# A change to a kernel

A Trainium2 kernel in Tile for eight cores. Each change is traced through the code before it is run; then its result is given, and at the end why.

## The inputs

From the reference program:

~~~python
D_MODEL = 1024
BATCH = 1
SEQ = 1024
DEPTH = 1
D_CONV = D_MODEL // 2
CONV_WIDTH = 31
M_INNER = D_MODEL // 2
M_HEADS = 4
M_HEAD_DIM = M_INNER // M_HEADS
QK_CONV_WIDTH = 4
CHUNK = 64
N_GROUPS = 4
E_PER_GROUP = 8
N_EXPERTS = N_GROUPS * E_PER_GROUP
TOP_K = 2
D_EXPERT = D_MODEL // 2
EXPERT_ROWS = 128
RMS_EPS = 1e-6
LN_EPS = 1e-5
IN_WIDTHS = (D_CONV, D_CONV, M_INNER, M_INNER, M_INNER, M_INNER, M_HEADS, M_HEADS, D_MODEL, D_MODEL)
D_IN = 2 * D_CONV + 4 * M_INNER + 2 * M_HEADS + 2 * D_MODEL
kernel_name = "hybrid_conformer_mlstm_hmoe_adaln"
_drawn_inputs = setup_float32
def setup_float32(seed: int = 0) -> dict:
    key = jax.random.key(0)
    ks = jax.random.split(key, 32)
    L, D = DEPTH, D_MODEL
    def nrm(k, shape, scale):
        return jax.random.normal(k, shape, jnp.float32) * scale
    b_if = jnp.concatenate([
        nrm(ks[6], (L, M_HEADS), 0.1),
        jnp.linspace(3.0, 6.0, M_HEADS, dtype=jnp.float32)[None, :] + nrm(ks[7], (L, M_HEADS), 0.1)], axis=-1)
    return {
        "x": nrm(ks[0], (BATCH, SEQ, D), 1.0),
        "c": nrm(ks[1], (BATCH, D), 1.0),
        "w_ada": nrm(ks[2], (L, D, 6 * D), 0.5 * D ** -0.5),
        "b_ada": nrm(ks[3], (L, 6 * D), 0.02),
        "g_norm1": 1.0 + nrm(ks[4], (L, D), 0.02),
        "w_in": nrm(ks[5], (L, D, D_IN), D ** -0.5),
        "b_if": b_if,
        "conv_dw_w": nrm(ks[8], (L, CONV_WIDTH, D_CONV), CONV_WIDTH ** -0.5),
        "conv_dw_b": nrm(ks[9], (L, D_CONV), 0.02),
        "conv_ln_g": 1.0 + nrm(ks[10], (L, D_CONV), 0.02),
        "conv_ln_b": nrm(ks[11], (L, D_CONV), 0.02),
        "w_conv_out": nrm(ks[12], (L, D_CONV, D), D_CONV ** -0.5),
        "qk_conv_w": nrm(ks[13], (L, QK_CONV_WIDTH, 2 * M_INNER), QK_CONV_WIDTH ** -0.5),
        "qk_conv_b": nrm(ks[14], (L, 2 * M_INNER), 0.02),
        "m_norm_g": 1.0 + nrm(ks[15], (L, M_INNER), 0.02),
        "w_m_out": nrm(ks[16], (L, M_INNER, D), M_INNER ** -0.5),
        "w_out": nrm(ks[17], (L, D, D), D ** -0.5),
        "g_norm2": 1.0 + nrm(ks[18], (L, D), 0.02),
        "w_rg": nrm(ks[19], (L, D, N_GROUPS), D ** -0.5),
        "b_rg": nrm(ks[20], (L, N_GROUPS), 0.01),
        "w_re": nrm(ks[21], (L, D, N_EXPERTS), D ** -0.5),
        "b_re": nrm(ks[22], (L, N_EXPERTS), 0.01),
        "w_e_gate": nrm(ks[23], (L, N_EXPERTS, D, D_EXPERT), D ** -0.5),
        "w_e_up": nrm(ks[24], (L, N_EXPERTS, D, D_EXPERT), D ** -0.5),
        "w_e_down": nrm(ks[25], (L, N_EXPERTS, D_EXPERT, D), D_EXPERT ** -0.5),
        "g_final": 1.0 + nrm(ks[26], (D,), 0.02),
    }
def setup_float32(seed=0):
    import zlib
    import numpy as np
    out = dict(_drawn_inputs(seed))
    spreads = {}
    factors = {'b_ada': 2.913,
     'g_norm1': 8.0,
     'conv_dw_b': 8.0,
     'conv_ln_g': 8.0,
     'conv_ln_b': 8.0,
     'qk_conv_b': 8.0,
     'm_norm_g': 8.0,
     'g_norm2': 5.55,
     'b_rg': 8.0,
     'b_re': 8.0,
     'g_final': 2.8}
    for name, (base, spread) in spreads.items():
        noise = np.random.default_rng([zlib.crc32(name.encode()), seed]).standard_normal(out[name].shape)
        drawn = base * np.exp(spread * noise) if base else spread * noise
        out[name] = __import__('jax').numpy.asarray(drawn.astype(out[name].dtype))
    for name, factor in factors.items():
        out[name] = (out[name] * factor).astype(out[name].dtype)
    return out
def setup_inputs():
    return {k: jnp.asarray(v).astype(jnp.bfloat16) for k, v in setup_float32(0).items()}
~~~

## The kernel

This version passes the check below. Parts that the changes do not touch are left out, as marked.

~~~python
import numpy as np
import concourse.bass as bass
from concourse import mybir
from concourse.libnrt import get_dma_mask_from_physical, logical_to_physical_core_id, PhysicalAddress
RG = [list(range(8))]
NEG = -1.0e30
def input_shard_spec():
    return {}
def _const_table():
    t = np.zeros((128, 384), np.float32)
    p = np.arange(128)
    t[:, 0:128] = np.eye(128)
    t[:, 128:256] = (p[:, None] <= p[None, :])
    t[:, 256:384] = (p[:, None] < p[None, :])
    return t
def _core_table():
    t = np.zeros((8, 128, 784), np.float32)
    p = np.arange(128)
    for c in range(8):
        par, head = c & 1, c >> 1
        t[c, :, 0] = (1 - par) * 128.0 ** -0.5
        t[c, :, 1] = par * 128.0 ** -0.5
# ... lines 23 to 32 left out
def kernel(tc, ins, outs):
    nc = tc.nc
    bf, f32, f16, fr = (mybir.dt.bfloat16, mybir.dt.float32, mybir.dt.float16, mybir.dt.float32r)
    i32, u32 = mybir.dt.int32, mybir.dt.uint32
    AF, OP, AX = mybir.ActivationFunctionType, mybir.AluOpType, mybir.AxisListType
    V, S, G, T = nc.vector, nc.scalar, nc.gpsimd, nc.tensor
# ... lines 39 to 43 left out
    x, w_in = ins["x"], ins["w_in"]
    def bcast(ap, n):
        return ap.unsqueeze(len(ap.shape)).to_broadcast(list(ap.shape) + [n])
    def exch(o, i, pat, kind, **kw):
        with tc.collective(replica_groups=RG, shared_outs=[o], sems=1) as cc:
            (r,) = cc.sems
            inc = cc.remote_dma_broadcast_einops(o, i, remote_sem=r, **{kind: pat}, **kw)
            return cc.wait_inc(r, inc, acquire=[o])
    with (
        tc.sbuf_pool(name="keep", bufs=1) as K,
        tc.psum_pool(name="ps", bufs=8) as PS,
        tc.tile_pool(name="dr", bufs=1, space=bass.MemoryType.DRAM) as DR,
    ):
        def ps(shape, dt, name):
            return PS.tile(shape, dt, name=name, tag="b")
        F_ = tc.sbuf_pool(name="pf", bufs=1, side="right")
        PF = F_.__enter__()
        A = tc.sbuf_pool(name="pa", bufs=1)
        PA = A.__enter__()
        X_ = tc.sbuf_pool(name="px", bufs=1)
        PX = X_.__enter__()
        pidg = nc.gpsimd.partition_id()
        headg = (pidg >> 1).with_bounds(min_val=0, max_val=3)
        rowsA = PA.tile([64, 128], bf, name="rowsA")
        rowsB = PA.tile([64, 128], bf, name="rowsB")
        V.memset(rowsB[:], 0.0)
        def ld(dst, src, eng=None):
            return (eng or nc.sync).dma_start(out=dst, in_=src)
        r128 = lambda ap: ap.rearrange("(k p) -> k p", p=128)
        ct = K.tile([128, 384], f32, name="ct")
        wsrc = ins["w_ada"][0].rearrange("(k p) c -> p k c", p=128)
        wada1 = PX.tile([128, 8, 256], bf, name="wada1")
        wada2 = PX.tile([128, 8, 512], bf, name="wada2")
# ... lines 77 to 79 left out
        wr = PX.tile([128, 8, 840], bf, name="wr")
        def ldw(o, n, c0, eng):
            return ld(wr[:, :, o:o + n], w_in[0][:, ds(c0, n)].rearrange("(k p) c -> p k c", p=128), eng)
        pts = K.tile([128, 12], f32, name="pts")
# ... lines 84 to 91 left out
        for j in range(8):
            xt = PX.tile([128, 1024], bf, name="xt", bufs=7)
# ... lines 94 to 110 left out
        pt = PA.tile([128, 784], f32, name="pt")
        ld(pt[:, 12:784], ptab[:, :, 12:784][ds(pid, 1)].rearrange("o p f -> (o p) f"))
        dww = PA.tile([128, 64], bf, name="dww")
        V.memset(dww[:], 0.0)
        ld(dww[0:31, :], ins["conv_dw_w"][0][:, ds(pid * 64, 64)])
        bdw = PA.tile([128, 64], bf, name="bdw")
        V.memset(bdw[:], 0.0)
        ld(bdw[0:1, :], ins["conv_dw_b"][0].rearrange("(o c) -> o c", o=1)[:, ds(pid * 64, 64)])
        bif8 = PA.tile([128, 8], bf, name="bif8")
        ld(bif8[:], ins["b_if"][0:1, :].to_broadcast([128, 8]))
        brt = PA.tile([128, 36], bf, name="brt")
        ld(brt[:, 0:4], ins["b_rg"][0:1, :].to_broadcast([128, 4]))
        ld(brt[:, 4:36], ins["b_re"][0:1, :].to_broadcast([128, 32]))
        xo = K.tile([128, 1024], bf, name="xo")
        ld(xo[:], x[0][ds(pid * 128, 128), :])
        wrt_b = PA.tile([128, 8, 36], bf, name="wrt_b")
# ... lines 127 to 129 left out
        def load_expert(pool, e, offs=None):
            out, dmas = [], []
            for q, (nm, key, kt, n) in enumerate((("wg", "w_e_gate", 8, 512), ("wu", "w_e_up", 8, 512), ("wd", "w_e_down", 4, 1024))):
                kw = {} if offs is None else {"offset": offs + 8192 * q}
                t = pool.tile([128, kt, n], bf, name=f"{nm}{e}", **kw)
                src = ins[key][0][ds(pid + 8 * e, 1)].rearrange("o (k p) f -> p (o k) f", p=128)
                for h in range(2):
                    sl = slice(h * kt // 2, (h + 1) * kt // 2)
                    dmas.append(ld(t[:, sl, :], src[:, sl, :]))
                out.append(t)
            wts.append(out)
            return dmas
        def after(insts, name):
            for q in insts:
                tc.add_manual_dep(q.ins, name.ins.name, mybir.DependencyInfo(mybir.DependencyClass.Sync, mybir.DependencyReason.DATA), reason="order of loads")
        wout = PF.tile([128, 8, 1024], fr, name="wout", offset=0)
# ... lines 146 to 148 left out
        ybufs = [DR.tile([1024, 512], bf, name=f"ybuf{h}") for h in range(2)]
        zt = PA.tile([128, 64], bf, name="zt")
# ... lines 151 to 153 left out
        idf, tri, stri = ct[:, 0:128], ct[:, 128:256], ct[:, 256:384]
        idb = K.tile([128, 128], bf, name="idb")
        V.tensor_copy(idb[:], idf)
        nhf = K.tile([128, 8], f32, name="nhf")
        V.memset(nhf[:], -0.5)
        def rsq(out, ms, n=1):
            G.tensor_tensor(out, ms, nhf[:, 0:n], op=OP.pow)
        cols = K.tile([128, 128], f32, name="cols")
        prc = ps([128, 8], bf, "prc")
        T.transpose(prc[:], rowsA[0:8, :], idb[0:8, 0:8])
        cc8 = PA.tile([128, 8], f32, name="cc8")
        V.tensor_copy(cc8[:], prc[:])
        sc = PA.tile([128, 8], f32, name="sc")
        th = PA.tile([128, 8], f32, name="th")
# ... lines 168 to 170 left out
        cs = PA.tile([128, 8, 2], f16, name="cs")
        V.tensor_copy(cs[:, :, 0], sc[:])
        V.tensor_tensor(cs[:, :, 1], sc[:], cs[:, :, 0], op=OP.subtract)
        def matvec(w, n, name):
# ... lines 175 to 178 left out
            snd = K.tile([128, n], f32, name="ms" + name)
            mt = PA.tile([128, n, 2], f32, name="mt" + name)
# ... lines 181 to 184 left out
            rcv = K.tile([128, 8, n], f32, name="mr" + name)
# ... lines 186 to 190 left out
        ss = PA.tile([128, 8], f32, name="ss")
        rstd = PA.tile([128, 8], f32, name="rstd")
        junk = PX.tile([128, 1024], bf, name="junk")
        xT = PX.tile([128, 8, 1024], fr, name="xT")
        def x_tile(j):
            S.activation(junk[:], xts[j][:], AF.Square, accum_out=ss[:, j:j + 1])
            px = ps([128, 8, 128], bf, "px")
            for k in range(8):
                T.transpose(px[:, k, :], xts[j][:, 128 * k:128 * k + 128], idb[:])
            V.tensor_copy(xT[:, :, 128 * j:128 * j + 128], px[:])
        def rstd_half(h):
            c = slice(4 * h, 4 * h + 4)
            i = G.tensor_scalar(rstd[:, c], ss[:, c], 1.0 / 1024, 1e-6, op0=OP.mult, op1=OP.add)
            tc.add_manual_dep(i.ins, mwait.ins.name, mybir.DependencyInfo(mybir.DependencyClass.NoSync, mybir.DependencyReason.DATA), reason="after the exchange")
            rsq(rstd[:, c], rstd[:, c], 4)
        rbc = PX.tile([128, 1024], f32, name="rbc")
        def rbc_half(h):
            p1 = ps([128, 512], f32, "p1")
            for j4 in range(4):
                j = 4 * h + j4
                T.matmul(p1[:, 128 * j4:128 * j4 + 128], rstd[:, j:j + 1].to_broadcast([128, 128]), idf, start=True, stop=True)
            S.copy(rbc[:, 512 * h:512 * h + 512], p1[:])
        mod = K.tile([128, 48], f32, name="mod")
        V.tensor_tensor(mod[:, 0:16], mr1[:].rearrange("p r f -> p (r f)"), cols[:, 16:32], op=OP.add)
        a1 = K.tile([128, 8], f32, name="a1")
        V.scalar_tensor_tensor(a1[:], mod[:, 8:16], 1.0, cols[:, 8:16], op0=OP.add, op1=OP.mult)
        sh16 = K.tile([128, 8], f16, name="sh16")
        V.tensor_copy(sh16[:], mod[:, 0:8])
        wc = PX.tile([128, 8, 384], fr, name="wc")
        wt = PX.tile([128, 8, 452], fr, name="wt")
# ... lines 221 to 225 left out
        ifm = PA.tile([128, 8, 2, 4], f32, name="ifm")
        V.tensor_tensor(ifm[:], wr[:, :, 832:840].rearrange("p k (a b) -> p k a b", a=2),
                        pts[:, 4:12].rearrange("p (a b) -> p a b", a=2).unsqueeze(1).to_broadcast([128, 8, 2, 4]), op=OP.mult)
        ifs = PA.tile([128, 8, 2], f32, name="ifs")
        V.tensor_reduce(ifs[:], ifm[:], axis=AX.X, op=OP.add)
        ifb = PA.tile([128, 8, 2], bf, name="ifb")
# ... lines 232 to 235 left out
        sht = PX.tile([128, 452], f32, name="sht")
# ... lines 237 to 245 left out
        vt = PA.tile([128, 8, 130], fr, name="vt")
        cst = PA.tile([128, 2], f32, name="cst")
# ... lines 248 to 250 left out
        gsend = PA.tile([128, 8, 320], f16, name="gsend")
        ift = PA.tile([128, 8, 4], f32, name="ift")
        def setup_columns():
# ... lines 254 to 260 left out
            shc = PA.tile([128, 4], f32, name="shc")
            V.tensor_copy(shc[:, 0:3], psh[:, 0:3])
            V.tensor_scalar(shc[:, 3:4], shc[:, 2:3], 0.5, None, op0=OP.mult)
            nsh = PA.tile([128, 2], f32, name="nsh")
            V.tensor_scalar(nsh[:], shc[:, 0:2], -1.0, None, op0=OP.mult)
            qkb = PA.tile([128, 2], f32, name="qkb")
# ... lines 267 to 270 left out
            dw2 = PA.tile([32, 128], bf, name="dw2")
            V.tensor_copy(dw2[:].rearrange("p (d c) -> p d c", d=2), dww[0:32, :].unsqueeze(1).to_broadcast([32, 2, 64]))
            T.matmul(pw[:], dw2[:], idb[0:32, 0:32], start=True, stop=True)
            wl = PA.tile([128, 32], f32, name="wl")
            V.tensor_scalar(wl[:], pw[:], 0.5, None, op0=OP.mult)
            wp = PA.tile([128, 16], f32, name="wp")
# ... lines 277 to 279 left out
            D = PA.tile([128, 16, 64], f16, name="D")
# ... lines 281 to 283 left out
            for g in range(2):
                dq = PA.tile([128, 4, 128], f16, name=f"dq{g}")
# ... lines 286 to 291 left out
        for j in range(8):
# ... lines 293 to 296 left out
            if j >= 2 and j % 2 == 0:
                for k in range((j - 2) // 2 * 3, min(8, (j - 2) // 2 * 3 + 3)):
                    S.activation(wc[:, k, :], wr[:, k, 0:384], AF.Copy, scale=a1[:, k:k + 1])
            if j == 5:
                sc_ = setup_columns()
# ... lines 302 to 306 left out
            zj = PX.tile([128, 452], f32, name="zj", bufs=2)
            V.scalar_tensor_tensor(zj[:], pz[:], rstd[:, j:j + 1], sht[:], op0=OP.mult, op1=OP.add)
            S.activation(gsend[:, j, :], zj[:, 128:448], AF.Tanh, scale=0.5)
            S.copy(vt[:, j, 0:128], zj[:, 0:128])
            G.tensor_copy(ift[:, j, :], zj[:, 448:452])
        shc, nsh, qkb, D, dqs = (sc_[k] for k in ("shc", "nsh", "qkb", "D", "dqs"))
        U = PA.tile([128, 1064], f16, name="U")
        V.memset(U[:, 0:33], 0.0)
        for h in range(2):
            hs = slice(512 * h, 512 * h + 512)
            pz = ps([128, 512], f32, "pz")
            for k in range(8):
                T.matmul(pz[:], wc[:, k, 256:384], xT[:, k, hs], start=k == 0, stop=k == 7)
            tz = PX.tile([128, 512], f32, name="tz", bufs=2)
            V.tensor_tensor(tz[:], pz[:], rbc[:, hs], op=OP.mult)
            tb = PX.tile([64, 512], f32, name="tb", bufs=2)
            S.activation(tb[:], tz[64:128, :], AF.Tanh, scale=0.5, bias=shc[64:128, 3:4])
            V.tensor_scalar(tz[0:64, :], tz[0:64, :], shc[0:64, 2:3], None, op0=OP.add)
            V.scalar_tensor_tensor(U[0:64, 32 + 512 * h:544 + 512 * h], tb[:], 1.0, tz[0:64, :], op0=OP.add, op1=OP.mult)
            S.copy(U[64:128, 33 + 512 * h:545 + 512 * h], U[0:64, 32 + 512 * h:544 + 512 * h])
        qk = []
        for g in range(2):
            raw = PA.tile([128, 1032], f16, name=f"raw{g}")
            V.tensor_copy(raw[:, 0:8], nsh[:, g:g + 1].to_broadcast([128, 8]))
            qk.append(raw)
        def qk_half(g, h):
            pz = ps([128, 512], f32, "pz")
            for k in range(8):
                T.matmul(pz[:], wc[:, k, 128 * g:128 * g + 128], xT[:, k, 512 * h:512 * h + 512], start=k == 0, stop=k == 7)
            V.tensor_tensor(qk[g][:, 8 + 512 * h:520 + 512 * h], pz[:], rbc[:, 512 * h:512 * h + 512], op=OP.mult)
        bsel = PA.tile([128, 2, 4], f32, name="bsel")
        V.tensor_tensor(bsel[:], bif8[:].rearrange("p (a b) -> p a b", a=2), pts[:, 4:12].rearrange("p (a b) -> p a b", a=2), op=OP.mult)
        bia = PA.tile([128, 2], f32, name="bia")
        V.tensor_reduce(bia[:], bsel[:], axis=AX.X, op=OP.add)
        ig = PA.tile([128, 2, 8], f32, name="ig")
        V.tensor_tensor(ig[:].rearrange("p a j -> p j a"), ift[:, :, 0:2], ift[:, :, 2:4], op=OP.add)
        V.tensor_tensor(ig[:], ig[:], bcast(bia[:], 8), op=OP.add)
        ab = PA.tile([128, 8], f32, name="ab")
        V.scalar_tensor_tensor(ab[:], ig[:, 1, :], -1.0, ig[:, 1, :], op0=OP.mult, op1=OP.max)
        S.activation(ab[:], ab[:], AF.Exp, scale=-1.0)
        S.activation(ab[:], ab[:], AF.Ln, bias=1.0)
        lf = PA.tile([128, 8], f32, name="lf")
        V.scalar_tensor_tensor(lf[:], ig[:, 1, :], 0.0, ab[:], op0=OP.min, op1=OP.subtract)
        qk_half(0, 0)
        pF = ps([8, 256], f32, "pF")
        T.matmul(pF[:, 0:128], lf[:], tri, start=True, stop=True)
        T.matmul(pF[:, 128:256], ig[:, 0, :], idf, start=True, stop=True)
        Fs = PA.tile([8, 256], f32, name="Fs")
        V.tensor_copy(Fs[:], pF[:])
        qk_half(0, 1)
        po = ps([8, 1], f32, "po")
        T.matmul(po[:], stri[0:8, 0:8], Fs[:, 127:128], start=True, stop=True)
        off = PA.tile([8, 1], f32, name="off")
        V.tensor_copy(off[:], po[:])
        F = PA.tile([8, 128], f32, name="F")
        V.tensor_scalar(F[:], Fs[:, 0:128], off[:], None, op0=OP.add)
        gr = PA.tile([8, 128], f32, name="gr")
        V.tensor_tensor(gr[:], Fs[:, 128:256], F[:], op=OP.subtract)
        cm = PA.tile([8, 128], f32, name="cm")
        V.tensor_tensor_scan(cm[:], gr[:], gr[:], 0.0, op0=OP.max, op1=OP.max)
        onesb = PA.tile([128, 128], bf, name="onesb")
        V.memset(onesb[:], 1.0)
        csend = PA.tile([128, 8, 64], f32, name="csend")
        pcv = ps([128, 8, 64], f32, "pcv")
        for j in range(8):
            for m in range(16):
                o = 32 + 128 * j - 2 * m
                T.matmul(pcv[:, j, :], U[:, o:o + 128], D[:, 15 - m, :], start=m == 0, stop=False)
            T.matmul(pcv[:, j, :], onesb[:], bdw[:], start=False, stop=True)
        S.copy(csend[:], pcv[:])
        ptm = ps([8, 8], f32, "ptm")
        T.matmul(ptm[:], cm[:, 127:128].to_broadcast([8, 8]), idf[0:8, 0:8], start=True, stop=True)
        tm = PA.tile([8, 8], f32, name="tm")
        V.tensor_tensor(tm[:], ptm[:], tri[0:8, 0:8], op=OP.mult)
        tms = PA.tile([8, 8], f32, name="tms")
        sl = PA.tile([8, 8], f32, name="sl")
        V.tensor_scalar(sl[:], tri[0:8, 0:8], -1.0, 1.0, op0=OP.mult, op1=OP.add)
        V.tensor_tensor(tms[:], ptm[:], sl[:], op=OP.mult)
        pmx = PA.tile([8, 1], f32, name="pmx")
        V.tensor_reduce(pmx[:], tms[:], axis=AX.X, op=OP.max)
        nM = PA.tile([8, 128], f32, name="nM")
        V.tensor_scalar(nM[:], cm[:], pmx[:], -1.0, op0=OP.max, op1=OP.mult)
        nmt = PA.tile([8, 128], f32, name="nmt")
        V.tensor_tensor(nmt[:], nM[:], F[:], op=OP.subtract)
        qk_half(1, 0)
        qk_half(1, 1)
        pnm = ps([128, 512], f32, "pnm")
        for i in range(4):
            T.matmul(pnm[:, 128 * i:128 * i + 128], pt[0:8, 272 + 128 * i:400 + 128 * i], nM[:], start=True, stop=True)
        nmb = PA.tile([128, 512], f32, name="nmb")
        S.copy(nmb[:], pnm[:])
        pgc = ps([128, 16], f32, "pgc")
        T.matmul(pgc[:, 0:8], gr[:], idf[0:8, 0:8], start=True, stop=True)
        T.matmul(pgc[:, 8:12], nmt[:], pt[0:8, 268:272], start=True, stop=True)
        gc = PA.tile([128, 12], f32, name="gc")
        V.tensor_copy(gc[:], pgc[:, 0:12])
        flo = PA.tile([128, 4], f32, name="flo")
        S.activation(flo[:], gc[:, 8:12], AF.Exp)
        dgA = PA.tile([128, 2, 512], f32, name="dgA")
        for a in range(2):
            V.tensor_tensor(dgA[:, a, :].rearrange("p (i t) -> p i t", i=4), nmb[:].rearrange("p (i t) -> p i t", i=4),
                            pt[:, 12 + 128 * a:140 + 128 * a].unsqueeze(1).to_broadcast([128, 4, 128]), op=OP.add)
        grcv = K.tile([128, 8, 320], f16, name="grcv")
        exch(grcv[:], gsend[:], "R p S f -> S p R f", "rearrange")
        mr2, _ = matvec(wada2, 4, "2")
        V.tensor_tensor(mod[:, 16:48], mr2[:].rearrange("p r f -> p (r f)"), cols[:, 32:64], op=OP.add)
        bc = K.tile([128, 5, 8], f32, name="bc")
        V.tensor_scalar(bc[:, 0, :], mod[:, 16:24], 0.5, None, op0=OP.mult)
        V.scalar_tensor_tensor(bc[:, 1, :], mod[:, 32:40], 1.0, cols[:, 86:94], op0=OP.add, op1=OP.mult)
        V.tensor_copy(bc[:, 2, :], mod[:, 24:32])
        V.tensor_copy(bc[:, 3, :], mod[:, 40:48])
        V.tensor_copy(bc[:, 4, :], cols[:, 94:102])
        crcv = K.tile([128, 8, 64], f32, name="crcv")
        exch(crcv[:], csend[:], "R p S f -> S p R f", "rearrange")
        X_.__exit__(None, None, None)
        W_ = tc.sbuf_pool(name="pw", bufs=1, side="right", reuse_waits="tile")
        PW = W_.__enter__()
        Y_ = tc.sbuf_pool(name="py", bufs=1, reuse_waits="tile")
        PY = Y_.__enter__()
        wco = PW.tile([128, 4, 1024], bf, name="wco", offset=0)
        ld(wco[:], ins["w_conv_out"][0].rearrange("(k p) c -> p k c", p=128))
        wmo = PW.tile([128, 4, 1024], bf, name="wmo", offset=8192)
        ld(wmo[:], ins["w_m_out"][0].rearrange("(k p) c -> p k c", p=128))
        load_expert(PW, 0, 16384)
        Es = []
        for s in range(8):
            i0 = s // 2
            n = 512 - 128 * i0
            E = PY.tile([128, n], f32, name=f"E{s}")
            S.activation(E[:, 0:128], dgA[:, s % 2, 128 * i0:128 * i0 + 128], AF.Exp, bias=gc[:, s:s + 1])
            if n > 128:
                S.activation(E[:, 128:n], nmb[:, 128 * i0 + 128:512], AF.Exp, bias=gc[:, s:s + 1])
            Es.append(E)
        qT = PA.tile([128, 512], f16, name="qT")
        kT = PA.tile([128, 1024], f16, name="kT")
        for g in range(2):
            dq = dqs[g]
            for h in range(2):
# ... lines 445 to 447 left out
                if g == 1:
                    S.activation(kT[:, 512 * h:512 * h + 512], pq[:], AF.Silu, bias=qkb[:, 1:2])
                else:
                    qs = PY.tile([128, 2, 2, 128], f32, name="qs", bufs=2)
                    S.activation(qs[:].rearrange("p a b c -> p (a b c)"), pq[:], AF.Silu, bias=qkb[:, 0:1])
                    q0 = PY.tile([128, 2, 128], f32, name="q0", bufs=2)
                    V.tensor_scalar(q0[:], qs[:, :, 0, :], pts[:, 0:1], None, op0=OP.mult)
                    V.scalar_tensor_tensor(qT[:, 256 * h:256 * h + 256].rearrange("p (a c) -> p a c", a=2),
                                           qs[:, :, 1, :], pts[:, 1:2], q0[:], op0=OP.mult, op1=OP.add)
        P = [PY.tile([128, 512 - 128 * (q // 2)], fr, name=f"P{q}") for q in range(8)]
        for s in range(8):
            i0 = s // 2
            n = 512 - 128 * i0
            pS = ps([128, 512], f32, "pS")
            T.matmul(pS[:, 0:n], kT[:, 128 * s:128 * s + 128], qT[:, 128 * i0:512], start=True, stop=True)
            V.tensor_tensor(P[s][:], pS[:, 0:n], Es[s][:], op=OP.mult)
        hs_ = PY.tile([128, 8, 128], f32, name="hs_")
# ... lines 465 to 469 left out
        den = PY.tile([128, 4], f32, name="den")
# ... lines 471 to 475 left out
        dpar = PY.tile([128, 2, 4], f32, name="dpar")
        for a in range(2):
            V.tensor_scalar(dpar[:, a, :], den[:], pts[:, 2 + a:3 + a], None, op0=OP.mult)
        for i in range(4):
            for a in range(2):
                if a:
                    S.activation(hs_[:, 2 * i + a, :], pav[i // 2][:, i % 2, 0:128], AF.Copy, scale=dpar[:, a, i:i + 1])
                else:
                    V.tensor_scalar(hs_[:, 2 * i + a, :], pav[i // 2][:, i % 2, 0:128], dpar[:, a, i:i + 1], None, op0=OP.mult)
        hrcv = K.tile([128, 8, 128], f32, name="hrcv")
        hwait = exch(hrcv[:], hs_[:], "R p S f -> S p R f", "rearrange")
        wrt = K.tile([128, 8, 36], f32, name="wrt")
        G.tensor_copy(wrt[:], wrt_b[:])
        brf = K.tile([128, 36], f32, name="brf")
        G.tensor_copy(brf[:], brt[:])
        Y_.__exit__(None, None, None)
        A.__exit__(None, None, None)
        K2_ = tc.sbuf_pool(name="keep2", bufs=1, reuse_waits="tile")
        K2 = K2_.__enter__()
        B_ = tc.sbuf_pool(name="pb", bufs=1, reuse_waits="tile")
        PB = B_.__enter__()
        after(load_expert(PW, 1, 40960), hwait)
        W2_ = tc.sbuf_pool(name="pw2", bufs=1, side="right", reuse_waits="tile")
        PW2 = W2_.__enter__()
        after(load_expert(PW2, 2), hwait)
        def row_bc(dst, m):
            for h in range(2):
                pb = ps([128, 512], f32, "pb")
                for k4 in range(4):
                    k = 4 * h + k4
                    T.matmul(pb[:, 128 * k4:128 * k4 + 128], bc[:, m, k:k + 1].to_broadcast([128, 128]), idf, start=True, stop=True)
                S.copy(dst[:, 512 * h:512 * h + 512], pb[:])
        gtb = K2.tile([128, 2, 1024], f32, name="gtb")
        def layer_stats(src, n, out, name):
            st = PB.tile([128, 6], f32, name="bn" + name, bufs=2)
            V.bn_stats(st[:], src)
            V.bn_aggr(out, st[:])
        mv = PB.tile([128, 2], f32, name="mv")
        layer_stats(crcv[:].rearrange("p r c -> p (r c)"), 512, mv[:], "c")
        rs = PB.tile([128, 1], f32, name="rs")
        V.tensor_scalar(rs[:], mv[:, 1:2], 1e-5, None, op0=OP.add)
        rsq(rs[:], rs[:])
        un = PB.tile([128, 512], f32, name="un")
        V.tensor_scalar(un[:], crcv[:].rearrange("p r c -> p (r c)"), mv[:, 0:1], rs[:], op0=OP.subtract, op1=OP.mult)
        pu = ps([128, 4, 128], f32, "pu")
        uT = PB.tile([128, 4, 128], f32, name="uT")
        uh = PB.tile([128, 2, 4, 128], bf, name="uh")
        for k in range(4):
            T.transpose(pu[:, k, :], un[:, 128 * k:128 * k + 128], idf)
        for k in range(4):
            S.activation(uT[:, k, :], pu[:, k, :], AF.Silu, scale=cols[:, 64 + k:65 + k], bias=cols[:, 68 + k:69 + k])
        row1 = PB.tile([128, 1024], f32, name="row1")
        row_bc(row1[:], 0)
        V.tensor_copy(uh[:, 0], uT[:])
        V.tensor_tensor(uh[:, 1], uT[:], uh[:, 0], op=OP.subtract)
        pyas = []
        for h in range(2):
            hs = slice(512 * h, 512 * h + 512)
            pya = ps([128, 512], f32, "pya")
            for k in range(8):
                T.matmul(pya[:], uh[:, k // 4, k % 4, :], wco[:, k % 4, hs], start=k == 0, stop=k == 7)
            pyas.append(pya)
        row_bc(gtb[:, 0], 3)
        row_bc(gtb[:, 1], 4)
        hm = PB.tile([128, 4, 128], f32, name="hm")
        hv = hrcv[:].rearrange("p (h a) c -> p h a c", a=2)
        V.tensor_tensor(hm[:], hv[:, :, 0, :], hv[:, :, 1, :], op=OP.add)
        mh = PB.tile([128, 4, 2], f32, name="mh")
        for h in range(4):
            layer_stats(hm[:, h, :], 128, mh[:, h, :], "h")
        rh = PB.tile([128, 4], f32, name="rh")
        V.tensor_scalar(rh[:], mh[:, :, 1], 1e-5, None, op0=OP.add)
        rsq(rh[:], rh[:], 4)
        for h in range(4):
            V.tensor_scalar(hm[:, h, :], hm[:, h, :], mh[:, h, 0:1], rh[:, h:h + 1], op0=OP.subtract, op1=OP.mult)
        ho = PB.tile([128, 512], f32, name="ho")
        V.scalar_tensor_tensor(ho[:].rearrange("p (r c) -> p r c", r=8), grcv[:, :, 256:320], 1.0,
                               hm[:].rearrange("p h c -> p (h c)").rearrange("p (r c) -> p r c", r=8), op0=OP.add, op1=OP.mult)
        ph = ps([128, 4, 128], f32, "ph")
        hT = PB.tile([128, 2, 4, 128], bf, name="hT")
        for k in range(4):
            T.transpose(ph[:, k, :], ho[:, 128 * k:128 * k + 128], idf)
        mg5 = PB.tile([128, 4], f32, name="mg5")
        V.tensor_scalar(mg5[:], cols[:, 72:76], 0.5, None, op0=OP.mult)
        V.tensor_tensor(hT[:, 0], ph[:], bcast(mg5[:], 128), op=OP.mult)
        for k in range(4):
            V.scalar_tensor_tensor(hT[:, 1, k, :], ph[:, k, :], mg5[:, k:k + 1], hT[:, 0, k, :], op0=OP.mult, op1=OP.subtract)
        t1s = []
        for h in range(2):
            pya = pyas[h]
            t1 = PB.tile([128, 512], f32, name="t1", bufs=2)
            V.scalar_tensor_tensor(t1[:].rearrange("p (r c) -> p r c", r=2), grcv[:, 2 * h:2 * h + 2, 0:256], 1.0,
                                   pya[:].rearrange("p (r c) -> p r c", r=2), op0=OP.add, op1=OP.mult)
            t1s.append(t1)
        mg = PB.tile([128, 1024], f32, name="mg")
        for h in range(2):
            hs = slice(512 * h, 512 * h + 512)
            pyb = ps([128, 512], f32, "pyb")
            for k in range(8):
                T.matmul(pyb[:], hT[:, k // 4, k % 4, :], wmo[:, k % 4, hs], start=k == 0, stop=k == 7)
            t2 = PB.tile([128, 512], f32, name="t2", bufs=2)
            V.scalar_tensor_tensor(t2[:].rearrange("p (r c) -> p r c", r=2), grcv[:, 4 + 2 * h:6 + 2 * h, 0:256], 1.0,
                                   pyb[:].rearrange("p (r c) -> p r c", r=2), op0=OP.add, op1=OP.mult)
            G.tensor_tensor(mg[:, hs], t1s[h][:], t2[:], op=OP.add)
        mT = PB.tile([128, 8, 128], fr, name="mT")
        for h in range(2):
            pmT = ps([128, 4, 128], f32, "pmT")
            for k in range(4):
                T.transpose(pmT[:, k, :], mg[:, 512 * h + 128 * k:512 * h + 128 * k + 128], idf)
            (S.copy if h else V.tensor_copy)(mT[:, 4 * h:4 * h + 4, :], pmT[:])
        x1 = K2.tile([128, 1024], f32, name="x1")
        s22 = PB.tile([128, 2], f32, name="s22")
        for h in range(2):
            hs = slice(512 * h, 512 * h + 512)
            py = ps([128, 512], f32, "py")
            for k in range(8):
                T.matmul(py[:], mT[:, k, :], wout[:, k, hs], start=k == 0, stop=k == 7)
            V.tensor_tensor(x1[:, hs], py[:], row1[:, hs], op=OP.mult)
            V.tensor_tensor(x1[:, hs], x1[:, hs], xo[:, hs], op=OP.add)
            jk = PB.tile([128, 512], bf, name="jk")
            S.activation(jk[:], x1[:, hs], AF.Square, accum_out=s22[:, h:h + 1])
        s2 = PB.tile([128, 1], f32, name="s2")
        V.tensor_tensor(s2[:], s22[:, 0:1], s22[:, 1:2], op=OP.add)
        V.tensor_scalar(s2[:], s2[:], 1.0 / 1024, 1e-6, op0=OP.mult, op1=OP.add)
        rsq(s2[:], s2[:])
        h2 = PB.tile([128, 1024], f32, name="h2")
        V.tensor_scalar(h2[:, 0:512], x1[:, 0:512], s2[:], None, op0=OP.mult)
        S.activation(h2[:, 512:1024], x1[:, 512:1024], AF.Copy, scale=s2[:])
        h2T = PB.tile([128, 8, 128], f32, name="h2T")
        h2Tb = PB.tile([128, 8, 128], bf, name="h2Tb")
        for h in range(2):
            pmT = ps([128, 4, 128], f32, "pmT")
            for k in range(4):
                T.transpose(pmT[:, k, :], h2[:, 512 * h + 128 * k:512 * h + 128 * k + 128], idf)
            for k4 in range(4):
                k = 4 * h + k4
                if h:
                    S.activation(h2T[:, k, :], pmT[:, k4, :], AF.Identity, scale=bc[:, 1, k:k + 1], bias=bc[:, 2, k:k + 1])
                else:
                    V.tensor_scalar(h2T[:, k, :], pmT[:, k4, :], bc[:, 1, k:k + 1], bc[:, 2, k:k + 1], op0=OP.mult, op1=OP.add)
            G.tensor_copy(h2Tb[:, 4 * h:4 * h + 4, :], h2T[:, 4 * h:4 * h + 4, :])
        ph2 = ps([128, 8, 128], bf, "ph2")
        for k in range(8):
            T.transpose(ph2[:, k, :], h2Tb[:, k, :], idb[:])
        h2b = PB.tile([128, 1024], bf, name="h2b")
        S.copy(h2b[:], ph2[:].rearrange("p k c -> p (k c)"))
        h2all = DR.tile([1024, 1024], bf, name="h2all")
        exch(h2all[:], h2b[:], "R p f -> S (R p) f", "repeat")
# ... lines 624 to 626 left out
        lg = PB.tile([128, 36], f32, name="lg")
        V.tensor_tensor(lg[:], pl[:], brf[:], op=OP.add)
        gm = PB.tile([128, 1], f32, name="gm")
        V.tensor_reduce(gm[:], lg[:, 0:4], axis=AX.X, op=OP.max)
        oh = PB.tile([128, 4], f32, name="oh")
        V.tensor_scalar(oh[:], lg[:, 0:4], gm[:], None, op0=OP.is_equal)
        tg = PB.tile([128, 4], f32, name="tg")
        V.tensor_scalar(tg[:], lg[:, 0:4], gm[:], None, op0=OP.subtract)
        S.activation(tg[:], tg[:], AF.Tanh, scale=0.5)
        tq = PB.tile([128, 4], f32, name="tq")
        V.tensor_scalar(tq[:], tg[:], -1.0, 1.0, op0=OP.mult, op1=OP.add)
        V.reciprocal(tq[:], tq[:])
        V.scalar_tensor_tensor(tg[:], tg[:], 1.0, tq[:], op0=OP.add, op1=OP.mult)
        pg = PB.tile([128, 1], f32, name="pg")
        V.tensor_reduce(pg[:], tg[:], axis=AX.X, op=OP.add)
        V.reciprocal(pg[:], pg[:])
        pen = PB.tile([128, 4], f32, name="pen")
        V.tensor_scalar(pen[:], oh[:], -1.0, -NEG, op0=OP.add, op1=OP.mult)
        lm = PB.tile([128, 4, 8], f32, name="lm")
# ... lines 646 to 648 left out
        m8 = PB.tile([128, 8], f32, name="m8")
        V.max(m8[:], lmf)
        dd = PB.tile([128, 2], f32, name="dd")
        V.tensor_tensor(dd[:, 0:1], m8[:, 0:1], m8[:, 1:2], op=OP.subtract)
        V.tensor_scalar(dd[:, 1:2], dd[:, 0:1], -1.0, None, op0=OP.mult)
        S.activation(dd[:], dd[:], AF.Tanh, scale=0.5)
        V.tensor_scalar(dd[:], dd[:], 1.0, 0.5, op0=OP.add, op1=OP.mult)
        V.tensor_scalar(dd[:], dd[:], pg[:], None, op0=OP.mult)
        e1 = PB.tile([128, 32], f32, name="e1")
        e2 = PB.tile([128, 32], f32, name="e2")
        V.tensor_scalar(e1[:], lmf, m8[:, 0:1], dd[:, 0:1], op0=OP.is_equal, op1=OP.mult)
        V.tensor_scalar(e2[:], lmf, m8[:, 1:2], dd[:, 1:2], op0=OP.is_equal, op1=OP.mult)
        rsend = PB.tile([128, 8, 4], f32, name="rsend")
        V.tensor_tensor(rsend[:].rearrange("p s e -> p e s"), e1[:].rearrange("p (e s) -> p e s", e=4), e2[:].rearrange("p (e s) -> p e s", e=4), op=OP.add)
        rw = K2.tile([128, 8, 4], f32, name="rw")
        wi = exch(rw[:], rsend[:], "R p S f -> S p R f", "rearrange")
        w3 = load_expert(PF, 3, 0)
        after(w3[2:], wi)
        B_.__exit__(None, None, None)
        M_ = tc.sbuf_pool(name="pm", bufs=1, reuse_waits="tile")
        PC = M_.__enter__()
        iot = PC.tile([128, 640], f16, name="iot")
        G.iota(iot[:], pattern=[[1, 640]], base=0, channel_multiplier=0, allow_small_or_imprecise_dtypes=True)
        base = PC.tile([128, 4], f32, name="base")
        G.iota(base[:], pattern=[[128, 4]], base=1, channel_multiplier=0, allow_small_or_imprecise_dtypes=True)
        ones_b = PC.tile([128, 128], bf, name="ones_b")
        V.memset(ones_b[:], 1.0)
        stri_b = PC.tile([128, 128], bf, name="stri_b")
        V.tensor_copy(stri_b[:], stri)
        tw = PC.tile([128, 8, 9], bf, name="tw")
        G.iota(tw[:, :, 0], pattern=[[1, 8]], base=0, channel_multiplier=0, allow_small_or_imprecise_dtypes=True)
        G.iota(tw[:, :, 1], pattern=[[0, 8]], base=0, channel_multiplier=1, allow_small_or_imprecise_dtypes=True)
        G.memset(tw[:, :, 4], 1.0)
        ind = PC.tile([128, 8, 4], bf, name="ind")
        V.tensor_scalar(ind[:], rw[:], 0.0, None, op0=OP.is_gt)
        prk = ps([128, 9, 4], f32, "prk")
        T.matmul(prk[:, 0:8, :], stri_b[:], ind[:], start=True, stop=False)
        for j in range(7):
            T.matmul(prk[:, j + 1:8, :], ones_b[:], ind[:, j, :].unsqueeze(1).to_broadcast([128, 7 - j, 4]), start=False, stop=j == 6)
        for j in range(8):
            T.matmul(prk[:, 8, :], ones_b[:], ind[:, j, :], start=j == 0, stop=j == 7)
        wtok = PC.tile([128, 8], f32, name="wtok")
        V.tensor_reduce(wtok[:], rw[:], axis=AX.X, op=OP.add)
        V.tensor_copy(tw[:, :, 2], wtok[:])
        V.tensor_tensor(tw[:, :, 3], wtok[:], tw[:, :, 2], op=OP.subtract)
        G.tensor_copy(tw[:, :, 5:9], ind[:])
        rks = PC.tile([128, 9, 4], f32, name="rks")
        V.tensor_copy(rks[:], prk[:])
        rk = rks[:, 0:8, :]
        t0 = PC.tile([128, 8, 4], f32, name="t0")
        t1_ = PC.tile([128, 8, 4], f32, name="t1_")
        isx = PC.tile([128, 8, 4], f32, name="isx")
        slot = PC.tile([128, 8], f32, name="slot")
        slx = PC.tile([128, 8], f32, name="slx")
        V.scalar_tensor_tensor(isx[:], rk, 128.0, ind[:], op0=OP.is_ge, op1=OP.mult)
        V.scalar_tensor_tensor(t0[:], rk, 128.0, ind[:], op0=OP.is_lt, op1=OP.mult)
        V.tensor_tensor(t1_[:], rk, base[:].unsqueeze(1).to_broadcast([128, 8, 4]), op=OP.add)
        V.tensor_tensor(t0[:], t0[:], t1_[:], op=OP.mult)
        V.tensor_reduce(slot[:], t0[:], axis=AX.X, op=OP.add)
        V.tensor_scalar(slot[:], slot[:], -1.0, None, op0=OP.add)
        oh = PC.tile([128, 8, 512], bf, name="oh")
        for j in range(8):
            V.tensor_scalar(oh[:, j, :], iot[:, 0:512], slot[:, j:j + 1], None, op0=OP.is_equal)
        def index(p_, n, iug, ius, wsl, name, tiles=None):
            sl, ix = tiles or (PC.tile([128, n, 9], f32, name="sl" + name), PC.tile([128, n], f32, name="ix" + name))
            V.tensor_copy(sl[:], p_)
            V.scalar_tensor_tensor(ix[:], sl[:, :, 0], 128.0, sl[:, :, 1], op0=OP.mult, op1=OP.add)
            V.tensor_copy(iug[:], ix[:])
            V.tensor_scalar(ix[:], ix[:], 2048.0, None, op0=OP.add)
            V.scalar_tensor_tensor(ix[:], sl[:, :, 4], -2048.0, ix[:], op0=OP.mult, op1=OP.add)
            V.tensor_copy(ius[:], ix[:])
            V.tensor_tensor(wsl[:], sl[:, :, 2], sl[:, :, 3], op=OP.add)
            return sl
        def fetch(iug, c, name, bufs=1, xg=None):
            xg = xg or PC.tile([128, 1024], bf, name=name, bufs=bufs)
            G.indirect_dma_start(out=xg[:], out_offset=None, in_=h2all[:], in_offset=bass.IndirectOffsetOnAxis(ap=iug[:, c:c + 1], axis=0))
            return xg
        def scatter(ys, h, ius, c):
            return G.indirect_dma_start(out=ybufs[h][:], out_offset=bass.IndirectOffsetOnAxis(ap=ius[:, c:c + 1], axis=0),
                                        in_=ys[:], in_offset=None, bounds_check=1023, oob_is_err=False)
        def turn(xg, name, eng, bufs=1, xT=None):
            pxg = ps([128, 8, 128], bf, "pxg")
            for k in range(8):
                T.transpose(pxg[:, k, :], xg[:, 128 * k:128 * k + 128], idb[:])
            xT = xT or PC.tile([128, 8, 128], bf, name=name, bufs=bufs)
            eng(xT[:], pxg[:])
            return xT
        def gate_up(e, xT, mask, name, bufs=1):
# ... lines 737 to 742 left out
            sg = PC.tile([128, 512], f32, name="sg" + name, bufs=bufs)
            S.activation(sg[:], pg_[:], AF.Silu)
            hb = PC.tile([128, 512], bf, name="hb" + name, bufs=bufs)
            if mask is None:
# ... lines 747 to 749 left out
            return hb
        def turn_h(hb, hT, eng):
            phb = ps([128, 4, 128], bf, "phb")
            for f in range(4):
                T.transpose(phb[:, f, :], hb[:, 128 * f:128 * f + 128], idb[:])
            eng(hT, phb[:])
        iug = PC.tile([128, 4], u32, name="iug")
        ius = PC.tile([128, 4], u32, name="ius")
        wsl = PC.tile([128, 4], f32, name="wsl")
# ... lines 759 to 764 left out
        ov = PC.tile([128, 5], f32, name="ov")
        V.memset(ov[:, 0:1], 0.0)
        V.tensor_scalar(ov[:, 1:5], rks[:, 8, :], -128.0, 0.0, op0=OP.add, op1=OP.max)
        cni = PC.tile([1, 8], i32, name="cni")
# ... lines 769 to 772 left out
        ovb = PC.tile([128, 4], f32, name="ovb")
        V.tensor_scalar(ovb[:], ov[:, 0:4], -127.0, None, op0=OP.add)
        V.tensor_tensor(t1_[:], rk, ovb[:].unsqueeze(1).to_broadcast([128, 8, 4]), op=OP.add)
        V.tensor_tensor(isx[:], isx[:], t1_[:], op=OP.mult)
        V.tensor_reduce(slx[:], isx[:], axis=AX.X, op=OP.add)
        V.tensor_scalar(slx[:], slx[:], -1.0, None, op0=OP.add)
        ohx = PC.tile([128, 8, 128], bf, name="ohx")
        xt_ = (PC.tile([128, 1], u32, name="ugx"), PC.tile([128, 1], u32, name="usx"), PC.tile([128, 1], f32, name="wsx"))
        slb = (PC.tile([128, 1, 9], f32, name="slx_"), PC.tile([128, 1], f32, name="ixx"))
        xgx = PC.tile([128, 1024], bf, name="xgx")
        xTx = PC.tile([128, 8, 128], bf, name="xTx")
        ya = PC.tile([128, 1024], f32, name="ya")
        def xindex(sx):
            for j in range(8):
                V.tensor_scalar(ohx[:, j, :], iot[:, 0:128], sx[:, j:j + 1], None, op0=OP.is_equal)
            pix = ps([128, 1, 9], f32, "pi")
            for j in range(8):
                T.matmul(pix[:, 0, :], ohx[:, j, :], tw[:, j, :], start=j == 0, stop=j == 7)
            sl = index(pix[:], 1, *xt_, "x", slb)
            return xt_, sl, fetch(xt_[0], 0, None, xg=xgx)
        def xblock(t, sl, xg, cnts):
            xT = turn(xg, None, V.tensor_copy, xT=xTx)
            V.memset(ya[:], 0.0)
            def one(e):
                hb = gate_up(e, xT, sl[:, 0, 5 + e:6 + e], "x")
                hT = PC.tile([128, 4, 128], bf, name="hTx")
                turn_h(hb, hT[:], V.tensor_copy)
                for h in range(2):
                    hs = slice(512 * h, 512 * h + 512)
                    pd = ps([128, 512], f32, "pd")
                    for f in range(4):
                        T.matmul(pd[:], hT[:, f, :], wts[e][2][:, f, hs], start=f == 0, stop=f == 3)
                    V.scalar_tensor_tensor(ya[:, hs], pd[:], t[2][:], ya[:, hs], op0=OP.mult, op1=OP.add)
            for e in range(4):
                if cnts is None:
# ... lines 808 to 811 left out
            for h in range(2):
                ys = PC.tile([128, 512], bf, name="ysx", bufs=2)
                V.tensor_tensor(ys[:], ya[:, 512 * h:512 * h + 512], gtb[:, 0, 512 * h:512 * h + 512], op=OP.mult)
                scatter(ys, h, t[1], 0)
        first = xindex(slx)
        cnts = [nc.values_load(cni[0:1, e:e + 1], min_val=0, max_val=1024) for e in range(4)]
        nov = nc.values_load(cni[0:1, 4:5], min_val=0, max_val=1024)
        hall = PC.tile([128, 4, 4, 128], bf, name="oh")
        xTs, hbs = [], []
        xTs.append(turn(xgs[0], "xT", V.tensor_copy, 2))
        for e in range(4):
            if e < 3:
                xTs.append(turn(xgs[e + 1], "xT", S.copy if e == 0 else V.tensor_copy, 2))
            hbs.append(gate_up(e, xTs[e], None, "", 2))
            if e:
                turn_h(hbs[e - 1], hall[:, e - 1], V.tensor_copy)
# ... lines 828 to 834 left out
        yrs = [PW.tile([128, 8, 512], bf, name=f"yr{h}", offset=8192 * h) for h in range(2)]
        scat = [[], []]
        with tc.collective(replica_groups=RG, shared_outs=[yrs[0][:], yrs[1][:]], sems=2) as cc:
            incs = []
            for h in range(2):
                hs = slice(512 * h, 512 * h + 512)
                for e in range(4):
                    ys = PC.tile([128, 512], bf, name="ys", bufs=4)
                    pd = ps([128, 512], f32, "pd")
                    for f in range(4):
                        T.matmul(pd[:], hall[:, e, f, :], wts[e][2][:, f, hs], start=f == 0, stop=f == 3)
                    V.scalar_tensor_tensor(ys[:], pd[:], wsl[:, e:e + 1], gtb[:, 0, hs], op0=OP.mult, op1=OP.mult)
                    i = scatter(ys, h, ius, e)
                    for o in scat[h]:
                        tc.declare_no_dep(i.ins, o.ins, reason="the experts of a core serve disjoint tokens")
                    scat[h].append(i)
                incs.append(cc.remote_dma_broadcast_einops(yrs[h][:], ybufs[h][:].rearrange("(s p) f -> p s f", p=128), remote_sem=cc.sems[h], rearrange="R p S f -> S p R f"))
            for h in range(2):
                cc.wait_inc(cc.sems[h], incs[h], acquire=[yrs[h][:]])
        M_.__exit__(None, None, None)
        D_ = tc.sbuf_pool(name="pd", bufs=1, reuse_waits="tile")
        PC = D_.__enter__()
        x2 = PC.tile([128, 1024], f32, name="x2")
        x2g = PC.tile([128, 1024], f32, name="x2g")
        oalls = [PC.tile([128, 8, 512], bf, name=f"oall{h}") for h in range(2)]
        for o in oalls:
            G.memset(o[:], 0.0)
        s33 = PC.tile([128, 2], f32, name="s33")
        for h in range(2):
# ... lines 864 to 868 left out
            jk2 = PC.tile([128, 512], bf, name="jk2")
            S.activation(jk2[:], x2[:, hs], AF.Square, scale=1.0 / 32, accum_out=s33[:, h:h + 1])
            V.tensor_tensor(x2g[:, hs], x2[:, hs], gtb[:, 1, hs], op=OP.mult)
        s3 = PC.tile([128, 1], f32, name="s3")
        V.scalar_tensor_tensor(s3[:], s33[:, 0:1], 1e-6, s33[:, 1:2], op0=OP.add, op1=OP.add)
        rsq(s3[:], s3[:])
        obs = [PC.tile([128, 512], bf, name=f"ob{h}") for h in range(2)]
# ... lines 876 to 896 left out
~~~

## The check

Each version is built for the chip and then run in the instruction-level simulator with its race detector on. The run must end, and the outputs must be finite and agree with the reference within bounds. A version can fail by a data race, a semaphore race, a deadlock, NaN or inf, wrong values, a read of memory that it has not written, or a refusal by the build. The simulator fills memory that was never written with NaN and refuses most reads of bytes that still belong to an earlier tile. Tile gives a tile its slot at its first write; tiles of one tag take their slots in the order in which the code first writes them, while other ready work may be reordered; a deadlock over slots is found when the kernel is built. The race detector takes semaphore waits and drains, with what follows from them, as order. Queue order serves between TensorE's matmuls and transposes, except in the row-tile case below; on another engine it does not order a compute instruction's write after an earlier compute instruction's read, whatever the distance. It also counts as data races, when nothing orders them, two engines on one PSUM bank and 32-partition quadrant, reads included; two matmuls from different row tiles of one tiling mode into one bank and quadrant; and two Pool instructions in which different Q7 cores both read or both write the same 16 partitions, the cores being counted from each operand's start partition. A wait on an engine's compute instruction covers its earlier compute instructions. Most reads of SBUF or PSUM bytes last written under another tensor's name are refused, padding included.

## Change 1, to the kernel above

~~~diff
--- before.py
+++ after.py
@@ -488,6 +488,42 @@
         G.tensor_copy(wrt[:], wrt_b[:])
         brf = K.tile([128, 36], f32, name="brf")
         G.tensor_copy(brf[:], brt[:])
+        def row_bc(dst, m):
+            for h in range(2):
+                pb = ps([128, 512], f32, "pb")
+                for k4 in range(4):
+                    k = 4 * h + k4
+                    T.matmul(pb[:, 128 * k4:128 * k4 + 128], bc[:, m, k:k + 1].to_broadcast([128, 128]), idf, start=True, stop=True)
+                S.copy(dst[:, 512 * h:512 * h + 512], pb[:])
+        def layer_stats(pool, src, n, out, name):
+            st = pool.tile([128, 6], f32, name="bn" + name, bufs=2)
+            V.bn_stats(st[:], src)
+            V.bn_aggr(out, st[:])
+        mv = PY.tile([128, 2], f32, name="mv")
+        layer_stats(PY, crcv[:].rearrange("p r c -> p (r c)"), 512, mv[:], "c")
+        rs = PY.tile([128, 1], f32, name="rs")
+        V.tensor_scalar(rs[:], mv[:, 1:2], 1e-5, None, op0=OP.add)
+        rsq(rs[:], rs[:])
+        un = PY.tile([128, 512], f32, name="un")
+        V.tensor_scalar(un[:], crcv[:].rearrange("p r c -> p (r c)"), mv[:, 0:1], rs[:], op0=OP.subtract, op1=OP.mult)
+        pu = ps([128, 4, 128], f32, "pu")
+        uT = PY.tile([128, 4, 128], f32, name="uT")
+        uh = PY.tile([128, 2, 4, 128], bf, name="uh")
+        for k in range(4):
+            T.transpose(pu[:, k, :], un[:, 128 * k:128 * k + 128], idf)
+        for k in range(4):
+            S.activation(uT[:, k, :], pu[:, k, :], AF.Silu, scale=cols[:, 64 + k:65 + k], bias=cols[:, 68 + k:69 + k])
+        row1 = PW.tile([128, 1024], f32, name="row1", offset=65536)
+        row_bc(row1[:], 0)
+        V.tensor_copy(uh[:, 0], uT[:])
+        V.tensor_tensor(uh[:, 1], uT[:], uh[:, 0], op=OP.subtract)
+        pyas = []
+        for h in range(2):
+            hs = slice(512 * h, 512 * h + 512)
+            pya = ps([128, 512], f32, "pya")
+            for k in range(8):
+                T.matmul(pya[:], uh[:, k // 4, k % 4, :], wco[:, k % 4, hs], start=k == 0, stop=k == 7)
+            pyas.append(pya)
         Y_.__exit__(None, None, None)
         A.__exit__(None, None, None)
         K2_ = tc.sbuf_pool(name="keep2", bufs=1, reuse_waits="tile")
@@ -498,51 +534,13 @@
         W2_ = tc.sbuf_pool(name="pw2", bufs=1, side="right", reuse_waits="tile")
         PW2 = W2_.__enter__()
         after(load_expert(PW2, 2), hwait)
-        def row_bc(dst, m):
-            for h in range(2):
-                pb = ps([128, 512], f32, "pb")
-                for k4 in range(4):
-                    k = 4 * h + k4
-                    T.matmul(pb[:, 128 * k4:128 * k4 + 128], bc[:, m, k:k + 1].to_broadcast([128, 128]), idf, start=True, stop=True)
-                S.copy(dst[:, 512 * h:512 * h + 512], pb[:])
         gtb = K2.tile([128, 2, 1024], f32, name="gtb")
-        def layer_stats(src, n, out, name):
-            st = PB.tile([128, 6], f32, name="bn" + name, bufs=2)
-            V.bn_stats(st[:], src)
-            V.bn_aggr(out, st[:])
-        mv = PB.tile([128, 2], f32, name="mv")
-        layer_stats(crcv[:].rearrange("p r c -> p (r c)"), 512, mv[:], "c")
-        rs = PB.tile([128, 1], f32, name="rs")
-        V.tensor_scalar(rs[:], mv[:, 1:2], 1e-5, None, op0=OP.add)
-        rsq(rs[:], rs[:])
-        un = PB.tile([128, 512], f32, name="un")
-        V.tensor_scalar(un[:], crcv[:].rearrange("p r c -> p (r c)"), mv[:, 0:1], rs[:], op0=OP.subtract, op1=OP.mult)
-        pu = ps([128, 4, 128], f32, "pu")
-        uT = PB.tile([128, 4, 128], f32, name="uT")
-        uh = PB.tile([128, 2, 4, 128], bf, name="uh")
-        for k in range(4):
-            T.transpose(pu[:, k, :], un[:, 128 * k:128 * k + 128], idf)
-        for k in range(4):
-            S.activation(uT[:, k, :], pu[:, k, :], AF.Silu, scale=cols[:, 64 + k:65 + k], bias=cols[:, 68 + k:69 + k])
-        row1 = PB.tile([128, 1024], f32, name="row1")
-        row_bc(row1[:], 0)
-        V.tensor_copy(uh[:, 0], uT[:])
-        V.tensor_tensor(uh[:, 1], uT[:], uh[:, 0], op=OP.subtract)
-        pyas = []
-        for h in range(2):
-            hs = slice(512 * h, 512 * h + 512)
-            pya = ps([128, 512], f32, "pya")
-            for k in range(8):
-                T.matmul(pya[:], uh[:, k // 4, k % 4, :], wco[:, k % 4, hs], start=k == 0, stop=k == 7)
-            pyas.append(pya)
-        row_bc(gtb[:, 0], 3)
-        row_bc(gtb[:, 1], 4)
         hm = PB.tile([128, 4, 128], f32, name="hm")
         hv = hrcv[:].rearrange("p (h a) c -> p h a c", a=2)
         V.tensor_tensor(hm[:], hv[:, :, 0, :], hv[:, :, 1, :], op=OP.add)
         mh = PB.tile([128, 4, 2], f32, name="mh")
         for h in range(4):
-            layer_stats(hm[:, h, :], 128, mh[:, h, :], "h")
+            layer_stats(PB, hm[:, h, :], 128, mh[:, h, :], "h")
         rh = PB.tile([128, 4], f32, name="rh")
         V.tensor_scalar(rh[:], mh[:, :, 1], 1e-5, None, op0=OP.add)
         rsq(rh[:], rh[:], 4)
@@ -662,6 +660,8 @@
         V.tensor_tensor(rsend[:].rearrange("p s e -> p e s"), e1[:].rearrange("p (e s) -> p e s", e=4), e2[:].rearrange("p (e s) -> p e s", e=4), op=OP.add)
         rw = K2.tile([128, 8, 4], f32, name="rw")
         wi = exch(rw[:], rsend[:], "R p S f -> S p R f", "rearrange")
+        row_bc(gtb[:, 0], 3)
+        row_bc(gtb[:, 1], 4)
         w3 = load_expert(PF, 3, 0)
         after(w3[2:], wi)
         B_.__exit__(None, None, None)
~~~

### Trace

1. The diff, hunk by hunk.
   - Hunk 1 puts `row_bc`, `layer_stats` (now taking a `pool`), the conv LayerNorm, `pu`, `uT`, `uh`, `row1` and both `pya` products before `Y_.__exit__`. The small tiles move from PB to PY, and `row1` moves to PW at offset 65536. PSUM tag "b" serves `pu`, two `pb` and two `pya`.
   - Hunk 2 removes those lines from after the opening of PB and PW2, removes both `row_bc(gtb...)` calls, and gives the "h" call `PB`.
   - Hunk 3 puts `row_bc(gtb[:, 0], 3)` and `row_bc(gtb[:, 1], 4)` after `wi = exch(rw...)`, before `load_expert(PF, 3, 0)` and `B_.__exit__`.

2. Does `row1` overlap another PW tile? `wco` is 4·1024·2 = 8192 bytes at 0 and `wmo` is 8192 at 8192. Expert 0 is three tiles of 8192 from 16384, ending at 40960. Expert 1 starts at 40960 and ends at 65536. `row1` is 4096 bytes, 65536 to 69632. `yrs` later takes 0 to 16384. All are disjoint where they live together. PW stays open past `V.tensor_tensor(x1[:, hs], py[:], row1[:, hs], op=OP.mult)`, so `row1` outlives its reads.

3. PW grows to 69632, which raises the question of space in each phase. The limit is about 208 KiB a partition. Tiles are padded to 32 bytes.
   - The phase of PX has no PW, so it is unchanged. It gives a bound on K + PA. PF is `wout`, 8·1024·4 = 32768. PX holds at least `wada1` 4096, `wada2` 8192, `wr` 13440, `xt` 14336, `junk` 2048, `xT` 32768, `rbc` 4096, `wc` 12288, `wt` 14464, `sht` about 1808, `zj` about 3616, `tz` 4096, `tb` 4096, together about 119344. Since that phase fits, K + PA is at most about 212,800 − 32768 − 119344, about 60,700.
   - In the phase of PY the right side is 32768 + 69632 = 102400, so PY may hold about 212,800 − 102400 − 60,700, about 49,700. The old PY has E 10240, P 10240, `qs` 4096, `q0` 2048, `hs_` 4096 and small tiles, about 31000. The new tiles are `un` 2048, `uT` 2048, `uh` 2048 and about 130 for `mv`, `rs`, `bnc`. About 37300 fits.
   - In the phase of PB, PB loses `un`, `uT`, `uh` and `row1`, 10240 bytes, against a right side only 4096 larger.

4. The phase of PM keeps PF, PW and PW2: 32768 + 69632 + 24576 = 126976, leaving about 85,900 on the left.
   - K: `ct` 1536, `pts` 64, `xo` 2048, `idb` 256, `nhf` 32, `cols` 512, `ms1` and `mr1` 96, `mod` 192, `a1` 32, `sh16` 32, `grcv` 5120, `ms2` and `mr2` 160, `bc` 160, `crcv` 2048, `hrcv` 4096, `wrt` 1152, `brf` 160, total 17696.
   - K2: 8192 + 4096 + 128 = 12416.
   - PM: tiles down to `slx` 2688, `oh` 8192 (shared with `hall` by name), index tiles about 290, four gathered tiles 8192, `ov`, `cni`, `ovb` 96, `ohx` 2048, the x index tiles 192, `xgx` 2048, `xTx` 2048, `ya` 4096, `sg` 4096, `hb` 2048, `sgx`, `hbx`, `hTx` 4096, `ysx` 2048, `xT` 4096, `ys` 4096, total about 50370.
   - The sum is about 80480, with some 5500 left. `gate_up` and the main index are partly left out; a further large tile there would matter, but none is visible.

5. Does the first write of `row1` touch bytes of another tile still in use? PW was opened after `X_.__exit__` with `reuse_waits="tile"`, so the first `S.copy(dst...)` waits for whichever PX tiles held those bytes. Both copies together write columns 0 to 1023 under the name `row1` before `x1` reads them.

6. Who writes the new early reads? `crcv` is a K tile, filled by `exch(crcv[:], csend[:], ...)`, whose `wait_inc` acquires it before the moved statistics. `bc[:, 0]` is written by `V.tensor_scalar(bc[:, 0, :], mod[:, 16:24], ...)`, earlier too. `cols` and `nhf` are older. `wco` is loaded at the head of PW. The chain `mv`, `rs`, `un`, `pu`, `uT`, `uh` is written in full in order: k = 0, k = 1, k = 2 and k = 3 each fill one 128-column slice of `pu` and `uT`; `uh[:, 0]` and `uh[:, 1]` follow, and k // 4 gives 0 for k = 0..3 and 1 for k = 4..7. Nothing unwritten is read.

7. PSUM: each of `pu`, `pb`, `pya` is 128·512·4, one bank. Can eight slots run dry? `pav` is released by the `hs_` writes, `pu` by the four activations, each `pb` by its `S.copy`. The two `pya` remain until the `t1` products, as they did. While they live, `ph` and other short tiles take the remaining six. The `pb` tiles of `gtb` are now first written after the routing tile and before `prk`; each needs only `bc`, `idf` and its copy. No holder waits for a later allocation.

8. Could the extended PY create a cycle with PW2 or the exchange? PW2 lies from about 86016 upward and may overlap the tail of PY, so `after(load_expert(PW2, 2), hwait)` may now wait for `uh` to be read by the `pya` products. Those need `wco`, whose load comes earlier on the sync queue, and `crcv`, whose exchange precedes everything moved. Neither needs expert 1, expert 2 or a later exchange. The waits point backwards only. The exchange of `hs_` is likewise sent before the moved block.

9. The removed block carried no explicit semaphore wait of its own. PB and K2 tiles that overlay PA or PY wait by tile, and both pools declare `reuse_waits="tile"`. `uh` and `un` are thus covered against `hm` and its successors. `rw` follows `gtb` and `x1` in K2, so the remotely written range keeps its place over PA.

10. `gtb`: does any reader come before its late write? The printed readers are `ys` in `xblock`, the `ys` products of the experts, and `x2g`. All follow `B_.__exit__`, hence both calls. K2 remains open, and `gtb[:, 0]` and `gtb[:, 1]` are each written in two halves, 0:512 and 512:1024.

11. Neighbours on the engines: on Pool, `rsq(rs...)` follows the copies to `wrt` and `brf`; the three touch different tiles, and the cross-engine order from V to G and back is Tile's. `un` has two pointer scalars, `mv[:, 0:1]` and `rs`, both of one dtype, f32, as legality requires. All operands keep start partition 0. The transposes of `un` are f32 into an f32 tile, and the ScalarE reads of PSUM write to SBUF.

12. Python names: `layer_stats(PB, hm[:, h, :], 128, mh[:, h, :], "h")` matches the new signature, and `bnc` in PY and `bnh` in PB do not collide. `pyas` is used later by `pya = pyas[h]`. The values computed are the same as before.

13. No certain fault appears. The riskiest new access is `row1` at PW offset 65536, with the 4096 bytes it costs the PM phase; the offset arithmetic of `load_expert(PW, 1, 40960)` closes the overlap, and the sum of step 4 leaves about 5 KiB. The remaining doubt is a build refusal over space. The forecast is that the version passes.

Verdict before the run: it passes the check (chance of passing: 86 in 100).

### Result

The version passed the check.

## Why change 1 passed

A near version deadlocked:

~~~text
concourse.bass_interp.DeadlockException: Deadlock detected!
Core 0, ins I-1125, BassTilePoolBoundary (release boundary of pool py) from kernel.py::527 deadlocked waiting for instruction I-1245, InstTensorTensor from kernel.py::591 to complete in instruction I-1125
Core 0, ins I-1125, BassTilePoolBoundary (release boundary of pool py) from kernel.py::527 deadlocked waiting for instruction I-1258, InstTensorTensor from kernel.py::591 to complete in instruction I-1125
Core 0, ins I-1125, BassTilePoolBoundary (release boundary of pool py) from kernel.py::527 deadlocked waiting for instruction I-3699, BassTileRelease from test.py::544 to start in instruction I-1125
[cut]
~~~

From that version to this one:

~~~diff
--- before.py
+++ after.py
@@ -514,5 +514,5 @@
         for k in range(4):
             S.activation(uT[:, k, :], pu[:, k, :], AF.Silu, scale=cols[:, 64 + k:65 + k], bias=cols[:, 68 + k:69 + k])
-        row1 = PY.tile([128, 1024], f32, name="row1")
+        row1 = PW.tile([128, 1024], f32, name="row1", offset=65536)
         row_bc(row1[:], 0)
         V.tensor_copy(uh[:, 0], uT[:])
~~~

The moved block ends in `Y_.__exit__`, but one of its results, `row1`, is read much later by `V.tensor_tensor(x1[:, hs], py[:], row1[:, hs], op=OP.mult)`. The line that keeps this right is `row1 = PW.tile([128, 1024], f32, name="row1", offset=65536)`: PW stays open past that read, and its bytes 65536 to 69632 begin where expert 1 ends (40960 + 3 · 8192).

The near version differs only in taking `row1` from PY. Its message shows the release boundary of pool `py` (I-1125) waiting for I-1245 and I-1258, two `InstTensorTensor` from one source line. Counting lines from the hunk headers puts that line at the `x1` product, run for h = 0 and 1. The rule comes from the message: a pool's release boundary waits for the accesses of its tiles.

Both products come after the boundary in the code and need `mT`, a tile of PB, which is opened only after `py` is closed. That they in turn wait on I-1125 is the likely return path; the message is cut before it. The other tiles moved into PY (`mv`, `rs`, `bnc`, `un`, `uT`, `uh`) have their last reads before `Y_.__exit__`, and the `pya` tiles lie in PSUM pool PS. The near version gave no program, so nothing of it reaches a chip.

The trace in hindsight. Step 2 decided it: "PW stays open past" the `x1` product, "so `row1` outlives its reads". This is the property the near version lacks. Recounted and correct: 119344 in step 3; 17696, 12416, 2688, 50370 and about 80480 in step 4;

Step 9 rests on a guess: "the remotely written range keeps its place" follows the order of the `tile()` calls; the addresses are not printed. Step 4's four gathered tiles and the contents of `gate_up` rest partly on left-out lines. The pass settles the doubt over space, since the build fitted the PM phase, and in the simulator the place of `rw`.

To carry over. When work is moved ahead of a pool's exit, list the last reader of each tile it creates; a tile read by instructions that use pools opened after that exit on the closed pool's bytes should come from a pool that stays open (here PW, at an offset free of its other live tiles), or the exit should stay behind that read.
